# A change to a kernel

A Trainium2 kernel in Tile. Each change is traced through the code before it is run; then its result is given, and at the end why.

## The reference

~~~python
import numpy as np
def setup_inputs():
    batch, m, k, n = 16, 512, 1024, 768
    return {
        "x": np.random.randn(batch, m, k).astype(np.float32),
        "w1": np.random.randn(k, n).astype(np.float32),
        "w2": np.random.randn(k, n).astype(np.float32),
    }
def reference(x: np.ndarray, w1: np.ndarray, w2: np.ndarray) -> np.ndarray:
    y1 = np.matmul(x, w1)
    y2 = np.matmul(x, w2)
    return (np.tanh(y1) * y2).astype(np.float32)
import numpy as _np_drawn
_drawn = setup_inputs
def setup_inputs():
    _np_drawn.random.seed(238801550)
    return _drawn()
~~~

## The kernel

This version passes the check below.

~~~python
from contextlib import ExitStack
import concourse.bass as bass
import concourse.tile as tile
from concourse import mybir
from concourse._compat import with_exitstack
ACT = mybir.ActivationFunctionType
ALU = mybir.AluOpType
@with_exitstack
def kernel_body(
    ctx: ExitStack,
    tc: tile.TileContext,
    x: bass.AP,
    w1: bass.AP,
    w2: bass.AP,
    out: bass.AP,
):
    nc = tc.nc
    P = 128
    B, M, K = x.shape
    _, N = w1.shape
    BM = B * M
    KO = K // P
    KH = KO // 2
    MT = BM // P
    Q = N // 2
    CH = 256
    NC = N // CH
    HEAD = 6
    PAIRS = (MT - HEAD) // 2
    bf16 = mybir.dt.bfloat16
    f16 = mybir.dt.float16
    f32 = mybir.dt.float32
    i32 = mybir.dt.int32
    xf = x.flatten_outer_dims().rearrange("(mt p) k -> mt p k", p=P)
    of = out.flatten_outer_dims().rearrange("(mt p) n -> mt p n", p=P)
    wr = [w.rearrange("(ko ki) n -> ki ko n", ki=P) for w in (w1, w2)]
    pool = lambda name, bufs: ctx.enter_context(tc.tile_pool(name=name, bufs=bufs))
    once = pool("once", 1)
    xfpool = pool("xf", 4)
    xhpool = pool("xh", 4)
    xtpool = pool("xt", 8)
    spool = pool("s", 3)
    htpool = pool("ht", 2)
    opool = pool("o", 4)
    smpool = pool("sm", 4)
    pspool = ctx.enter_context(tc.tile_pool(name="ps", bufs=1, space=bass.MemoryType.PSUM))
    banks = [pspool.tile([P, 512], f32, name=f"bank{i}") for i in range(8)]
    pin = tc.keep_in_program_order
    head_stack = ExitStack()
    head = head_stack.enter_context(tc.tile_pool(name="head", bufs=1, side="right"))
    w_f = [head.tile([P, KO, N], f32, name=f"wf{t}") for t in range(2)]
    w_b = [head.tile([P, NC, 2, CH], bf16, name=f"wb{k}") for k in range(KO)]
    asum_w = once.tile([P, 2, KO], f32, name="asum_w")
    junk = once.tile([P, K], bf16, name="junk")
    ones = once.tile([P, P], f32, name="ones")
    wt = [{n: (head if n == "b12" else once).tile([P, KH, Q], f16, name=f"{n}_{t}") for n in ("b11", "b12", "b21", "b22", "t1", "t2", "t3", "t4")}
          for t in range(2)]
    pin(nc.vector.memset(ones, 1.0))
    hx = {}
    def load_head_x(mt):
        x_b = xhpool.tile([P, K], bf16, tag="xh", name="x_b")
        pin(nc.gpsimd.dma_start(x_b, xf[mt]))
        xT = xtpool.tile([P, KO, P], bf16, tag="xT", name="xTb")
        pin(nc.sync.dma_start_transpose(xT, x_b))
        hx[mt] = xT
    def load_w(t, k):
        pin(nc.sync.dma_start(w_f[t][:, k, :], wr[t][:, k, :]))
    def prep_w(t, k):
        pin(nc.vector.tensor_copy(w_b[k][:, :, t, :], w_f[t][:, k, :].rearrange("p (c j) -> p c j", j=CH)))
        pin(nc.scalar.activation(junk[:, :N], w_f[t][:, k, :], ACT.Abs, accum_out=asum_w[:, t, k:k + 1]))
    xs = {}
    xts = {}
    pair_sum = {}
    pair_p = {}
    pair_r = {}
    def load_x(mt):
        t = xfpool.tile([P, K], f32, tag="xf", name="x_f")
        pin(nc.gpsimd.dma_start(t, xf[mt]))
        xs[mt] = t
    def abs_x(i, h):
        if h == 0:
            pair_sum[i] = smpool.tile([P, 2], f32, tag="asum", name="asum")
        pin(nc.scalar.activation(junk, xs[HEAD + 2 * i + h], ACT.Abs, accum_out=pair_sum[i][:, h:h + 1]))
    def powers(total, n, tag):
        p = smpool.tile([P, n], f32, tag=tag, name=tag)
        pin(nc.vector.tensor_scalar(p.bitcast(i32), total.bitcast(i32), 0x7F800000, None, ALU.bitwise_and))
        pin(nc.vector.tensor_scalar(p, p, 2.0 ** -100, 2.0 ** 100, ALU.max, ALU.min))
        r = smpool.tile([P, n], f32, tag=tag + "r", name=tag + "r")
        pin(nc.vector.reciprocal(r, p))
        return p, r
    def scale_x(i):
        pair_p[i], pair_r[i] = powers(pair_sum[i], 2, "p")
    def cast_x(i, h):
        mt = HEAD + 2 * i + h
        xh = xhpool.tile([P, K], f16, tag="xh", name="x_h")
        pin(nc.vector.tensor_scalar(xh, xs.pop(mt), pair_r[i][:, h:h + 1], 2.0 ** 12, ALU.mult, ALU.mult))
        xT = xtpool.tile([P, KO, P], f16, tag="xT", name="xT")
        pin(nc.sync.dma_start_transpose(xT, xh))
        xts[mt] = xT
    st = {}
    def blocks(i):
        u, l = xts.pop(HEAD + 2 * i), xts.pop(HEAD + 2 * i + 1)
        st[i, "a11"], st[i, "a12"] = u[:, :KH, :], u[:, KH:, :]
        st[i, "a21"], st[i, "a22"] = l[:, :KH, :], l[:, KH:, :]
    def s_block(i, n):
        s = spool.tile([P, KH, P], f16, tag=n, name=n)
        a, b, op = {"s1": ("a21", "a22", ALU.add), "s2": ("s1", "a11", ALU.subtract),
                    "s3": ("a11", "a21", ALU.subtract), "s4": ("a12", "s2", ALU.subtract)}[n]
        pin(nc.vector.tensor_tensor(s, st[i, a], st[i, b], op))
        st[i, n] = s
    rs = {}
    def out_scales(i, h):
        r = smpool.tile([P, 2], f32, tag=f"out_r{h}", name="out_r")
        pin(nc.vector.tensor_scalar(r, w_inv, pair_p[i][:, h:h + 1], None, ALU.mult))
        rs[i, h] = r
    PRODUCTS = {"p1": ("a11", "b11"), "p2": ("a12", "b21"), "p3": ("s4", "b22"), "p4": ("a22", "t4"),
                "p5": ("s1", "t1"), "p6": ("s2", "t2"), "p7": ("s3", "t3")}
    def product(i, t, n, bank, start, stop):
        a, b = PRODUCTS[n]
        for k in range(KH):
            pin(nc.tensor.matmul(bank[:, :Q], st[i, a][:, k, :], wt[t][b][:, k, :],
                                 start=start and k == 0, stop=stop and k == KH - 1,
                                 skip_group_check=True))
    for mt in range(2):
        load_head_x(mt)
    load_w(0, 0)
    load_w(1, 0)
    for mt in range(2, 4):
        load_head_x(mt)
    for k in range(1, KO):
        for t in range(2):
            load_w(t, k)
    for mt in range(4, HEAD):
        load_head_x(mt)
    for mt in range(HEAD, HEAD + 4):
        load_x(mt)
    for k in range(KO):
        for t in range(2):
            prep_w(t, k)
    ho = {}
    def head_mm(bank, mt, k, c):
        pin(nc.tensor.matmul(bank, hx[mt][:, k, :], w_b[k][:, c, :, :].rearrange("p h j -> p (h j)"),
                             start=k == 0, stop=k == KO - 1))
    def head_finish(bank, mt, c):
        if mt not in ho:
            ho[mt] = opool.tile([P, N], f32, tag="o", name="o")
        t1 = htpool.tile([P, CH], f32, tag="th", name="th")
        pin(nc.scalar.activation(t1[:, :CH], bank[:, :CH], ACT.Tanh))
        pin(nc.vector.tensor_tensor(ho[mt][:, c * CH:(c + 1) * CH], t1[:, :CH], bank[:, CH:], ALU.mult))
    for k in range(KO):
        for mt in range(4):
            for c in range(2):
                head_mm(banks[2 * mt + c], mt, k, c)
    tot = smpool.tile([P, 2], f32, tag="tot", name="tot")
    pin(nc.vector.tensor_reduce(tot, asum_w, mybir.AxisListType.X, ALU.add))
    for c in range(2):
        head_finish(banks[c], 0, c)
    pin(nc.tensor.matmul(banks[0][:, :2], ones, tot, start=True, stop=True))
    tot_all = smpool.tile([P, 2], f32, tag="tot", name="tot")
    pin(nc.vector.tensor_copy(tot_all, banks[0][:, :2]))
    w_p, w_r = powers(tot_all, 2, "wp")
    w_inv = once.tile([P, 2], f32, name="w_inv")
    pin(nc.vector.tensor_scalar(w_inv, w_p, 2.0 ** -24, None, ALU.mult))
    w_scale = once.tile([P, 2], f32, name="w_scale")
    pin(nc.vector.tensor_scalar(w_scale, w_r, 2.0 ** 12, None, ALU.mult))
    for mt in range(1, 4):
        for c in range(2):
            head_finish(banks[2 * mt + c], mt, c)
    for mt in range(4):
        for k in range(KO):
            head_mm(banks[1 + mt], mt, k, 2)
        head_finish(banks[1 + mt], mt, 2)
        pin(nc.sync.dma_start(of[mt], ho.pop(mt)))
    def cast_w(t, n, eng):
        kh, nh = int(n[1]) - 1, int(n[2]) - 1
        src = w_f[t][:, kh * KH:(kh + 1) * KH, nh * Q:(nh + 1) * Q]
        if eng == "dve":
            pin(nc.vector.tensor_scalar(wt[t][n], src, w_scale[:, t:t + 1], None, ALU.mult))
        else:
            pin(nc.scalar.activation(wt[t][n], src, ACT.Copy, scale=w_scale[:, t:t + 1]))
    def t_block(t, n):
        a, b = {"t1": ("b12", "b11"), "t2": ("b22", "t1"), "t3": ("b22", "b12"), "t4": ("b21", "t2")}[n]
        pin(nc.vector.tensor_tensor(wt[t][n], wt[t][a], wt[t][b], ALU.subtract))
    for i in range(2):
        for h in range(2):
            abs_x(i, h)
        scale_x(i)
        for h in range(2):
            cast_x(i, h)
    for n in ("b11", "b12", "b21", "b22"):
        cast_w(1, n, "act")
    for n in ("b11", "b12"):
        cast_w(0, n, "dve")
    t_block(0, "t1")
    for n in ("b21", "b22"):
        cast_w(0, n, "dve")
    for n in ("t2", "t3", "t4"):
        t_block(0, n)
    for mt in range(4, HEAD):
        for c in range(NC):
            b = banks[(3 * mt + c) % 8]
            for k in range(KO):
                head_mm(b, mt, k, c)
            head_finish(b, mt, c)
        pin(nc.sync.dma_start(of[mt], ho.pop(mt)))
    for n in ("t1", "t2", "t3", "t4"):
        t_block(1, n)
    head_stack.close()
    cpool = ctx.enter_context(tc.tile_pool(name="c", bufs=2, side="right", reuse_waits="tile"))
    tpool = ctx.enter_context(tc.tile_pool(name="t", bufs=2, side="right", reuse_waits="tile"))
    events = []
    def at(time, fn, *args):
        events.append((time, len(events), fn, args))
    UNITS = 2 * PAIRS
    ub = {}
    outs = {}
    tanhs = {}
    def op_seed(u):
        pin(nc.scalar.activation(ub[u]["b"][:, :Q], ub[u]["a"][:, :Q], ACT.Copy))
    def copy_out(u, bank, name):
        c = cpool.tile([P, Q], f32, tag=name, name=name)
        pin(nc.scalar.activation(c, ub[u][bank][:, :Q], ACT.Copy))
        ub[u][name] = c
    def add_out(u, bank, other, name):
        c = cpool.tile([P, Q], f32, tag=name, name=name)
        pin(nc.vector.tensor_tensor(c, ub[u][bank][:, :Q], ub[u][other], ALU.add))
        ub[u][name] = c
    def final(u, src, h, q, last):
        i, t = divmod(u, 2)
        v = ub[u][src][:, :Q]
        if t == 0:
            th = tpool.tile([P, Q], f32, tag=f"th{h}{q}", name="th")
            pin(nc.scalar.activation(th, v, ACT.Tanh, scale=rs[i, h][:, 0:1]))
            tanhs[i, h, q] = th
        else:
            if (i, h) not in outs:
                outs[i, h] = opool.tile([P, N], f32, tag="o", name="o")
            o = outs[i, h]
            pin(nc.vector.scalar_tensor_tensor(o[:, q * Q:(q + 1) * Q], v, rs[i, h][:, 1:2],
                                               tanhs.pop((i, h, q)), ALU.mult, ALU.mult))
            if last:
                pin(nc.sync.dma_start(of[HEAD + 2 * i + h], o))
    def begin(u):
        ub[u] = {"a": banks[u % 2], "b": banks[2 + u % 2], "d": banks[4 + u % 2]}
    for u in range(UNITS):
        i, t = divmod(u, 2)
        z = 7 * u
        at(z - 6.5, begin, u)
        at(z - 6, product, i, t, "p1", 0, True, False)
        at(z - 5, op_seed, u)
        at(z - 3, product, i, t, "p5", 2, True, False)
        at(z - 2, copy_out, u, "d", "s5")
        at(z - 2, product, i, t, "p2", 0, False, True)
        at(z - 1, final, u, "a", 0, 0, False)
        at(z, product, i, t, "p6", 1, False, False)
        at(z + 1, copy_out, u, "b", "u2")
        at(z + 2, product, i, t, "p3", 2, False, True)
        at(z + 3, add_out, u, "d", "u2", "c12")
        at(z + 3, product, i, t, "p7", 1, False, False)
        at(z + 4, add_out, u, "b", "s5", "c22")
        at(z + 4.5, final, u, "c12", 0, 1, True)
        at(z + 5.5, final, u, "c22", 1, 1, False)
        at(z + 6, product, i, t, "p4", 1, False, True)
        at(z + 7, final, u, "b", 1, 0, True)
    for i in range(PAIRS):
        z = 14 * i - 6
        for h in range(2):
            at(z - 1.4 + 0.1 * h, out_scales, i, h)
        at(z - 7, blocks, i)
        for j, n in enumerate(("s1", "s2", "s3", "s4")):
            at(z - 6.5 + 1.3 * j, s_block, i, n)
        if i >= 2:
            for h in range(2):
                at(z - 42 + 4 * h, load_x, HEAD + 2 * i + h)
                at(z - 30 + 4 * h, abs_x, i, h)
            at(z - 25, scale_x, i)
            for h in range(2):
                at(z - 24 + 4 * h, cast_x, i, h)
    real = product
    def product(i, t, n, which, start, stop):
        u = 2 * i + t
        real(i, t, n, ub[u]["abd"[which]], start, stop)
    for _, _, fn, args in sorted(events, key=lambda e: e[:2]):
        (product if fn is real else fn)(*args)
_INS = ['x', 'w1', 'w2']
_OUTS = [((16, 512, 768), 'float32')]
def kernel(**inputs):
    import numpy as _np
    import concourse.bacc as _bacc
    import concourse.tile as _tile
    from concourse import mybir as _mybir
    from concourse.bass_utils import run_bass_kernel_spmd as _run
    nc = _bacc.Bacc("TRN2", target_bir_lowering=False, num_devices=1)
    arrays, args = {}, []
    for name in _INS:
        a = _np.ascontiguousarray(inputs[name])
        if a.dtype.kind in "iu":
            a = a.astype(_np.int64)
        arrays[f"in_{name}_dram"] = a
        args.append(nc.dram_tensor(f"in_{name}_dram", a.shape, _mybir.dt.from_np(a.dtype), kind="ExternalInput").ap())
    for i, (shape, dtype) in enumerate(_OUTS):
        dt = _mybir.dt.from_np(_np.dtype(dtype))
        args.append(nc.dram_tensor(f"out_{i}_dram", shape, dt, kind="ExternalOutput").ap())
    with _tile.TileContext(nc) as tc:
        kernel_body(tc, *args)
    r = _run(nc, [arrays], core_ids=[0])
    got = tuple(r.results[0][f"out_{i}_dram"] for i in range(len(_OUTS)))
    return got[0]
~~~

## The check

Each version is built for the chip and then run in the instruction-level simulator with its race detector on. The run must end, and the outputs must be finite and agree with the reference within bounds. A version can fail by a data race, a semaphore race, a deadlock, NaN or inf, wrong values, a read of memory that it has not written, or a refusal by the build. The simulator fills memory that was never written with NaN and refuses most reads of bytes that still belong to an earlier tile. Tile gives a tile its slot at its first write; tiles of one tag take their slots in the order in which the code first writes them, while other ready work may be reordered; a deadlock over slots is found when the kernel is built.

## Change 1, to the kernel above

~~~diff
--- before.py
+++ after.py
@@ -3,6 +3,7 @@
 import concourse.tile as tile
 from concourse import mybir
 from concourse._compat import with_exitstack
+from concourse.masks import make_identity
 ACT = mybir.ActivationFunctionType
 ALU = mybir.AluOpType
 @with_exitstack
@@ -36,12 +37,12 @@
     wr = [w.rearrange("(ko ki) n -> ki ko n", ki=P) for w in (w1, w2)]
     pool = lambda name, bufs: ctx.enter_context(tc.tile_pool(name=name, bufs=bufs))
     once = pool("once", 1)
-    xfpool = pool("xf", 4)
+    xfpool = pool("xf", 7)
     xhpool = pool("xh", 4)
-    xtpool = pool("xt", 8)
+    xtpool = pool("xt", 10)
+    htpool = pool("ht", 2)
+    hopool = pool("ho", 3)
     spool = pool("s", 3)
-    htpool = pool("ht", 2)
-    opool = pool("o", 4)
     smpool = pool("sm", 4)
     pspool = ctx.enter_context(tc.tile_pool(name="ps", bufs=1, space=bass.MemoryType.PSUM))
     banks = [pspool.tile([P, 512], f32, name=f"bank{i}") for i in range(8)]
@@ -50,24 +51,94 @@
     head = head_stack.enter_context(tc.tile_pool(name="head", bufs=1, side="right"))
     w_f = [head.tile([P, KO, N], f32, name=f"wf{t}") for t in range(2)]
     w_b = [head.tile([P, NC, 2, CH], bf16, name=f"wb{k}") for k in range(KO)]
-    asum_w = once.tile([P, 2, KO], f32, name="asum_w")
-    junk = once.tile([P, K], bf16, name="junk")
+    asum_w = once.tile([P, 2, KO + 1], f32, name="asum_w")
+    junk = once.tile([P, 2 * K], bf16, name="junk")
     ones = once.tile([P, P], f32, name="ones")
-    wt = [{n: (head if n == "b12" else once).tile([P, KH, Q], f16, name=f"{n}_{t}") for n in ("b11", "b12", "b21", "b22", "t1", "t2", "t3", "t4")}
+    ident = once.tile([P, P], bf16, name="ident")
+    wt = [{n: (head if n == "b12" else once).tile([P, KH, Q], f16, name=f"{n}_{t}")
+           for n in ("b11", "b12", "b21", "b22", "t1", "t2", "t3", "t4")}
           for t in range(2)]
-    pin(nc.vector.memset(ones, 1.0))
-    hx = {}
+    make_identity(nc, ident)
+    nc.gpsimd.memset(ones, 1.0)
+    events = []
+    def at(time, fn, *args):
+        events.append((time, len(events), fn, args))
+    def emit():
+        for _, _, fn, args in sorted(events, key=lambda e: e[:2]):
+            fn(*args)
+        events.clear()
+    WA = 2 * CH
+    hf, hb, hx, ho = {}, {}, {}, {}
     def load_head_x(mt):
-        x_b = xhpool.tile([P, K], bf16, tag="xh", name="x_b")
-        pin(nc.gpsimd.dma_start(x_b, xf[mt]))
-        xT = xtpool.tile([P, KO, P], bf16, tag="xT", name="xTb")
-        pin(nc.sync.dma_start_transpose(xT, x_b))
-        hx[mt] = xT
-    def load_w(t, k):
-        pin(nc.sync.dma_start(w_f[t][:, k, :], wr[t][:, k, :]))
-    def prep_w(t, k):
-        pin(nc.vector.tensor_copy(w_b[k][:, :, t, :], w_f[t][:, k, :].rearrange("p (c j) -> p c j", j=CH)))
-        pin(nc.scalar.activation(junk[:, :N], w_f[t][:, k, :], ACT.Abs, accum_out=asum_w[:, t, k:k + 1]))
+        hf[mt] = xfpool.tile([P, K], f32, tag="xf", name="x_f")
+        pin(nc.sync.dma_start(hf[mt], xf[mt]))
+    def cast_head_x(mt):
+        hb[mt] = xhpool.tile([P, K], bf16, tag="xh", name="x_b")
+        pin(nc.vector.tensor_copy(hb[mt], hf.pop(mt)))
+    def pe_transpose(mt, bank):
+        b = bank.bitcast(bf16)
+        for k in range(KO):
+            pin(nc.tensor.transpose(b[:, k * P:(k + 1) * P], hb[mt][:, k * P:(k + 1) * P], ident))
+    def evacuate(mt, bank):
+        hx[mt] = xtpool.tile([P, KO, P], bf16, tag="xT", name="xTb")
+        pin(nc.vector.tensor_copy(hx[mt].rearrange("p k m -> p (k m)"), bank.bitcast(bf16)))
+    def dma_transpose_head(mt):
+        hx[mt] = xtpool.tile([P, KO, P], bf16, tag="xT", name="xTb")
+        pin(nc.sync.dma_start_transpose(hx[mt], hb[mt]))
+    def load_wa(t, k):
+        pin(nc.sync.dma_start(w_f[t][:, k, :WA], wr[t][:, k, :WA]))
+    def load_wb(t):
+        pin(nc.sync.dma_start(w_f[t][:, :, WA:], wr[t][:, :, WA:]))
+    def cast_wa(t, k):
+        pin(nc.vector.tensor_copy(w_b[k][:, :2, t, :], w_f[t][:, k, :WA].rearrange("p (c j) -> p c j", j=CH)))
+    def cast_wb(t, k):
+        pin(nc.vector.tensor_copy(w_b[k][:, 2, t, :], w_f[t][:, k, WA:]))
+    def abs_wa(t, k):
+        pin(nc.scalar.activation(junk[:, :WA], w_f[t][:, k, :WA], ACT.Abs, accum_out=asum_w[:, t, k:k + 1]))
+    def abs_wb(t):
+        if t == 0:
+            pin(nc.scalar.activation(junk.rearrange("p (k j) -> p k j", j=CH), w_f[t][:, :, WA:], ACT.Abs,
+                                     accum_out=asum_w[:, t, KO:]))
+        else:
+            pin(nc.vector.tensor_reduce(asum_w[:, t, KO:], w_f[t][:, :, WA:], mybir.AxisListType.XY,
+                                        ALU.add, apply_absolute_value=True))
+    def head_mm(bank, mt, k, c):
+        pin(nc.tensor.matmul(bank, hx[mt][:, k, :], w_b[k][:, c, :, :].rearrange("p h j -> p (h j)"),
+                             start=k == 0, stop=k == KO - 1))
+    def head_tanh(bank, mt, c):
+        if mt not in ho:
+            ho[mt] = hopool.tile([P, N], f32, tag="o", name="o")
+        t1 = htpool.tile([P, CH], f32, tag="th", name="th")
+        pin(nc.scalar.activation(t1, bank[:, :CH], ACT.Tanh))
+        hf[mt, c] = t1
+    def head_mul(bank, mt, c):
+        pin(nc.vector.tensor_tensor(ho[mt][:, c * CH:(c + 1) * CH], hf.pop((mt, c)), bank[:, CH:], ALU.mult))
+    def head_store(mt):
+        pin(nc.sync.dma_start(of[mt], ho.pop(mt)))
+    ws = {}
+    def sum_w_partitions():
+        ws["tot"] = smpool.tile([P, 2], f32, tag="tot", name="tot")
+        pin(nc.vector.tensor_reduce(ws["tot"], asum_w, mybir.AxisListType.X, ALU.add))
+    def sum_w_all(bank):
+        pin(nc.tensor.matmul(bank[:, :2], ones, ws["tot"], start=True, stop=True))
+    def scale_w(bank):
+        tot = smpool.tile([P, 2], f32, tag="tot", name="tot")
+        pin(nc.vector.tensor_copy(tot, bank[:, :2]))
+        p, r = powers(tot, 2, "wp")
+        ws["inv"] = once.tile([P, 2], f32, name="w_inv")
+        pin(nc.vector.tensor_scalar(ws["inv"], p, 2.0 ** -24, None, ALU.mult))
+        ws["scale"] = once.tile([P, 2], f32, name="w_scale")
+        pin(nc.vector.tensor_scalar(ws["scale"], r, 2.0 ** 12, None, ALU.mult))
+    def cast_w(t, n, eng):
+        kh, nh = int(n[1]) - 1, int(n[2]) - 1
+        src = w_f[t][:, kh * KH:(kh + 1) * KH, nh * Q:(nh + 1) * Q]
+        if eng == "dve":
+            pin(nc.vector.tensor_scalar(wt[t][n], src, ws["scale"][:, t:t + 1], None, ALU.mult))
+        else:
+            pin(nc.scalar.activation(wt[t][n], src, ACT.Copy, scale=ws["scale"][:, t:t + 1]))
+    def t_block(t, n):
+        a, b = {"t1": ("b12", "b11"), "t2": ("b22", "t1"), "t3": ("b22", "b12"), "t4": ("b21", "t2")}[n]
+        pin(nc.vector.tensor_tensor(wt[t][n], wt[t][a], wt[t][b], ALU.subtract))
     xs = {}
     xts = {}
     pair_sum = {}
@@ -75,12 +146,12 @@
     pair_r = {}
     def load_x(mt):
         t = xfpool.tile([P, K], f32, tag="xf", name="x_f")
-        pin(nc.gpsimd.dma_start(t, xf[mt]))
+        pin(nc.sync.dma_start(t, xf[mt]))
         xs[mt] = t
     def abs_x(i, h):
         if h == 0:
             pair_sum[i] = smpool.tile([P, 2], f32, tag="asum", name="asum")
-        pin(nc.scalar.activation(junk, xs[HEAD + 2 * i + h], ACT.Abs, accum_out=pair_sum[i][:, h:h + 1]))
+        pin(nc.scalar.activation(junk[:, :K], xs[HEAD + 2 * i + h], ACT.Abs, accum_out=pair_sum[i][:, h:h + 1]))
     def powers(total, n, tag):
         p = smpool.tile([P, n], f32, tag=tag, name=tag)
         pin(nc.vector.tensor_scalar(p.bitcast(i32), total.bitcast(i32), 0x7F800000, None, ALU.bitwise_and))
@@ -111,7 +182,7 @@
     rs = {}
     def out_scales(i, h):
         r = smpool.tile([P, 2], f32, tag=f"out_r{h}", name="out_r")
-        pin(nc.vector.tensor_scalar(r, w_inv, pair_p[i][:, h:h + 1], None, ALU.mult))
+        pin(nc.vector.tensor_scalar(r, ws["inv"], pair_p[i][:, h:h + 1], None, ALU.mult))
         rs[i, h] = r
     PRODUCTS = {"p1": ("a11", "b11"), "p2": ("a12", "b21"), "p3": ("s4", "b22"), "p4": ("a22", "t4"),
                 "p5": ("s1", "t1"), "p6": ("s2", "t2"), "p7": ("s3", "t3")}
@@ -121,167 +192,144 @@
             pin(nc.tensor.matmul(bank[:, :Q], st[i, a][:, k, :], wt[t][b][:, k, :],
                                  start=start and k == 0, stop=stop and k == KH - 1,
                                  skip_group_check=True))
-    for mt in range(2):
-        load_head_x(mt)
-    load_w(0, 0)
-    load_w(1, 0)
-    for mt in range(2, 4):
-        load_head_x(mt)
-    for k in range(1, KO):
-        for t in range(2):
-            load_w(t, k)
-    for mt in range(4, HEAD):
-        load_head_x(mt)
-    for mt in range(HEAD, HEAD + 4):
-        load_x(mt)
+    x_due = (4.5, 7.0, 10.0, 13.0)
+    w_due = [6.0, 8.5, 11.5, 14.5, 16.0, 17.5, 19.0, 20.5]
+    for mt in range(4):
+        at(-2 + x_due[mt] / 100, load_head_x, mt)
+        at(x_due[mt], cast_head_x, mt)
+        at(x_due[mt] + 0.7, pe_transpose, mt, banks[6 + mt % 2])
+        at(x_due[mt] + 1.2, evacuate, mt, banks[6 + mt % 2])
     for k in range(KO):
         for t in range(2):
-            prep_w(t, k)
-    ho = {}
-    def head_mm(bank, mt, k, c):
-        pin(nc.tensor.matmul(bank, hx[mt][:, k, :], w_b[k][:, c, :, :].rearrange("p h j -> p (h j)"),
-                             start=k == 0, stop=k == KO - 1))
-    def head_finish(bank, mt, c):
-        if mt not in ho:
-            ho[mt] = opool.tile([P, N], f32, tag="o", name="o")
-        t1 = htpool.tile([P, CH], f32, tag="th", name="th")
-        pin(nc.scalar.activation(t1[:, :CH], bank[:, :CH], ACT.Tanh))
-        pin(nc.vector.tensor_tensor(ho[mt][:, c * CH:(c + 1) * CH], t1[:, :CH], bank[:, CH:], ALU.mult))
-    for k in range(KO):
+            at(-2 + w_due[k] / 100 + t / 1000, load_wa, t, k)
+            at(w_due[k] + 0.1 * t, cast_wa, t, k)
+            at(w_due[k] + 0.1 * t, abs_wa, t, k)
         for mt in range(4):
+            due = max(w_due[k] + 0.4, x_due[mt] + 2.0)
             for c in range(2):
-                head_mm(banks[2 * mt + c], mt, k, c)
-    tot = smpool.tile([P, 2], f32, tag="tot", name="tot")
-    pin(nc.vector.tensor_reduce(tot, asum_w, mybir.AxisListType.X, ALU.add))
-    for c in range(2):
-        head_finish(banks[c], 0, c)
-    pin(nc.tensor.matmul(banks[0][:, :2], ones, tot, start=True, stop=True))
-    tot_all = smpool.tile([P, 2], f32, tag="tot", name="tot")
-    pin(nc.vector.tensor_copy(tot_all, banks[0][:, :2]))
-    w_p, w_r = powers(tot_all, 2, "wp")
-    w_inv = once.tile([P, 2], f32, name="w_inv")
-    pin(nc.vector.tensor_scalar(w_inv, w_p, 2.0 ** -24, None, ALU.mult))
-    w_scale = once.tile([P, 2], f32, name="w_scale")
-    pin(nc.vector.tensor_scalar(w_scale, w_r, 2.0 ** 12, None, ALU.mult))
-    for mt in range(1, 4):
+                at(due + 0.01 * k + 0.001 * mt, head_mm, banks[2 * mt + c], mt, k, c)
+    for t in range(2):
+        at(-1.7 + t / 1000, load_wb, t)
+        for k in range(KO):
+            at(22.5 + 1.5 * t + 0.05 * k, cast_wb, t, k)
+        at(23.5 + t, abs_wb, t)
+    for mt in range(4, HEAD):
+        at(-1.6 + mt / 1000, load_head_x, mt)
+        at(26.8 + 0.1 * mt, cast_head_x, mt)
+        at(27 + 0.1 * mt, dma_transpose_head, mt)
+    for mt in range(4):
         for c in range(2):
-            head_finish(banks[2 * mt + c], mt, c)
-    for mt in range(4):
+            at(22 + mt + 0.5 * c, head_tanh, banks[2 * mt + c], mt, c)
+            at(22.2 + mt + 0.5 * c, head_mul, banks[2 * mt + c], mt, c)
         for k in range(KO):
-            head_mm(banks[1 + mt], mt, k, 2)
-        head_finish(banks[1 + mt], mt, 2)
-        pin(nc.sync.dma_start(of[mt], ho.pop(mt)))
-    def cast_w(t, n, eng):
-        kh, nh = int(n[1]) - 1, int(n[2]) - 1
-        src = w_f[t][:, kh * KH:(kh + 1) * KH, nh * Q:(nh + 1) * Q]
-        if eng == "dve":
-            pin(nc.vector.tensor_scalar(wt[t][n], src, w_scale[:, t:t + 1], None, ALU.mult))
-        else:
-            pin(nc.scalar.activation(wt[t][n], src, ACT.Copy, scale=w_scale[:, t:t + 1]))
-    def t_block(t, n):
-        a, b = {"t1": ("b12", "b11"), "t2": ("b22", "t1"), "t3": ("b22", "b12"), "t4": ("b21", "t2")}[n]
-        pin(nc.vector.tensor_tensor(wt[t][n], wt[t][a], wt[t][b], ALU.subtract))
-    for i in range(2):
-        for h in range(2):
-            abs_x(i, h)
-        scale_x(i)
-        for h in range(2):
-            cast_x(i, h)
-    for n in ("b11", "b12", "b21", "b22"):
-        cast_w(1, n, "act")
-    for n in ("b11", "b12"):
-        cast_w(0, n, "dve")
-    t_block(0, "t1")
-    for n in ("b21", "b22"):
-        cast_w(0, n, "dve")
-    for n in ("t2", "t3", "t4"):
-        t_block(0, n)
+            at(25 + 1.7 * mt + 0.2 * k, head_mm, banks[2 * mt], mt, k, 2)
+        at(26.8 + 1.7 * mt, head_tanh, banks[2 * mt], mt, 2)
+        at(27 + 1.7 * mt, head_mul, banks[2 * mt], mt, 2)
+        at(29 + 1.7 * mt, head_store, mt)
+    at(25.5, sum_w_partitions)
+    at(27, sum_w_all, banks[7])
+    at(27.5, scale_w, banks[7])
+    for j, n in enumerate(("b22", "b21")):
+        at(28 + 1.6 * j, cast_w, 0, n, "act")
+    for j, n in enumerate(("b11", "b12")):
+        at(28 + 0.9 * j, cast_w, 0, n, "dve")
+    for j, n in enumerate(("t1", "t3", "t2", "t4")):
+        at(30 + 0.9 * j, t_block, 0, n)
+    for j, n in enumerate(("b11", "b12", "b22", "b21")):
+        at(33.3 + 1.6 * j, cast_w, 1, n, "act")
+    for j, n in enumerate(("t1", "t3", "t2", "t4")):
+        at((37, 38.6, 39, 40.2)[j], t_block, 1, n)
     for mt in range(4, HEAD):
         for c in range(NC):
-            b = banks[(3 * mt + c) % 8]
+            bank = banks[(1, 3, 5, 7, 0, 2)[3 * (mt - 4) + c]]
+            due = 32 + 5.2 * (mt - 4) + 1.73 * c
             for k in range(KO):
-                head_mm(b, mt, k, c)
-            head_finish(b, mt, c)
-        pin(nc.sync.dma_start(of[mt], ho.pop(mt)))
-    for n in ("t1", "t2", "t3", "t4"):
-        t_block(1, n)
-    head_stack.close()
-    cpool = ctx.enter_context(tc.tile_pool(name="c", bufs=2, side="right", reuse_waits="tile"))
-    tpool = ctx.enter_context(tc.tile_pool(name="t", bufs=2, side="right", reuse_waits="tile"))
-    events = []
-    def at(time, fn, *args):
-        events.append((time, len(events), fn, args))
+                at(due + 0.2 * k, head_mm, bank, mt, k, c)
+            at(due + 1.9, head_tanh, bank, mt, c)
+            at(due + 2.3, head_mul, bank, mt, c)
+        at(due + 3.5, head_store, mt)
+    SLOT = 0.65
+    ORIGIN = 46.5
     UNITS = 2 * PAIRS
+    cpool, tpool, opool = [], [], []
     ub = {}
     outs = {}
     tanhs = {}
     def op_seed(u):
         pin(nc.scalar.activation(ub[u]["b"][:, :Q], ub[u]["a"][:, :Q], ACT.Copy))
     def copy_out(u, bank, name):
-        c = cpool.tile([P, Q], f32, tag=name, name=name)
+        c = cpool[0].tile([P, Q], f32, tag=name, name=name)
         pin(nc.scalar.activation(c, ub[u][bank][:, :Q], ACT.Copy))
         ub[u][name] = c
     def add_out(u, bank, other, name):
-        c = cpool.tile([P, Q], f32, tag=name, name=name)
+        c = cpool[0].tile([P, Q], f32, tag=name, name=name)
         pin(nc.vector.tensor_tensor(c, ub[u][bank][:, :Q], ub[u][other], ALU.add))
         ub[u][name] = c
-    def final(u, src, h, q, last):
+    def final(u, src, h, q):
         i, t = divmod(u, 2)
         v = ub[u][src][:, :Q]
         if t == 0:
-            th = tpool.tile([P, Q], f32, tag=f"th{h}{q}", name="th")
+            th = tpool[0].tile([P, Q], f32, tag=f"th{h}{q}", name="th")
             pin(nc.scalar.activation(th, v, ACT.Tanh, scale=rs[i, h][:, 0:1]))
             tanhs[i, h, q] = th
         else:
             if (i, h) not in outs:
-                outs[i, h] = opool.tile([P, N], f32, tag="o", name="o")
+                outs[i, h] = opool[0].tile([P, N], f32, tag="o", name="o")
             o = outs[i, h]
             pin(nc.vector.scalar_tensor_tensor(o[:, q * Q:(q + 1) * Q], v, rs[i, h][:, 1:2],
                                                tanhs.pop((i, h, q)), ALU.mult, ALU.mult))
-            if last:
-                pin(nc.sync.dma_start(of[HEAD + 2 * i + h], o))
+    def store(i, h):
+        pin(nc.sync.dma_start(of[HEAD + 2 * i + h], outs.pop((i, h))))
     def begin(u):
         ub[u] = {"a": banks[u % 2], "b": banks[2 + u % 2], "d": banks[4 + u % 2]}
+    def steady_pools():
+        head_stack.close()
+        for store_in, name, bufs in ((cpool, "c", 2), (tpool, "t", 2), (opool, "o", 4)):
+            store_in.append(ctx.enter_context(
+                tc.tile_pool(name=name, bufs=bufs, side="right", reuse_waits="tile")))
+    def slot(z):
+        return ORIGIN + SLOT * z
+    def unit_product(u, n, which, start, stop):
+        product(u // 2, u % 2, n, ub[u][which], start, stop)
     for u in range(UNITS):
         i, t = divmod(u, 2)
         z = 7 * u
-        at(z - 6.5, begin, u)
-        at(z - 6, product, i, t, "p1", 0, True, False)
-        at(z - 5, op_seed, u)
-        at(z - 3, product, i, t, "p5", 2, True, False)
-        at(z - 2, copy_out, u, "d", "s5")
-        at(z - 2, product, i, t, "p2", 0, False, True)
-        at(z - 1, final, u, "a", 0, 0, False)
-        at(z, product, i, t, "p6", 1, False, False)
-        at(z + 1, copy_out, u, "b", "u2")
-        at(z + 2, product, i, t, "p3", 2, False, True)
-        at(z + 3, add_out, u, "d", "u2", "c12")
-        at(z + 3, product, i, t, "p7", 1, False, False)
-        at(z + 4, add_out, u, "b", "s5", "c22")
-        at(z + 4.5, final, u, "c12", 0, 1, True)
-        at(z + 5.5, final, u, "c22", 1, 1, False)
-        at(z + 6, product, i, t, "p4", 1, False, True)
-        at(z + 7, final, u, "b", 1, 0, True)
+        at(slot(z - 6.5), begin, u)
+        at(slot(z - 6), unit_product, u, "p1", "a", True, False)
+        at(slot(z - 5), op_seed, u)
+        at(slot(z - 3), unit_product, u, "p5", "d", True, False)
+        at(slot(z - 2), copy_out, u, "d", "s5")
+        at(slot(z - 2), unit_product, u, "p2", "a", False, True)
+        at(slot(z - 1), final, u, "a", 0, 0)
+        at(slot(z), unit_product, u, "p6", "b", False, False)
+        at(slot(z + 1), copy_out, u, "b", "u2")
+        at(slot(z + 2), unit_product, u, "p3", "d", False, True)
+        at(slot(z + 3), add_out, u, "d", "u2", "c12")
+        at(slot(z + 3), unit_product, u, "p7", "b", False, False)
+        at(slot(z + 4), add_out, u, "b", "s5", "c22")
+        at(slot(z + 4.5), final, u, "c12", 0, 1)
+        at(slot(z + 5.5), final, u, "c22", 1, 1)
+        at(slot(z + 6), unit_product, u, "p4", "b", False, True)
+        at(slot(z + 7), final, u, "b", 1, 0)
+        if t == 1:
+            at(slot(z + 7), store, i, 0)
+            at(slot(z + 9.5), store, i, 1)
     for i in range(PAIRS):
         z = 14 * i - 6
         for h in range(2):
-            at(z - 1.4 + 0.1 * h, out_scales, i, h)
-        at(z - 7, blocks, i)
+            at(slot(z - 1.4 + 0.1 * h), out_scales, i, h)
+        at(slot(z - 7), blocks, i)
         for j, n in enumerate(("s1", "s2", "s3", "s4")):
-            at(z - 6.5 + 1.3 * j, s_block, i, n)
-        if i >= 2:
-            for h in range(2):
-                at(z - 42 + 4 * h, load_x, HEAD + 2 * i + h)
-                at(z - 30 + 4 * h, abs_x, i, h)
-            at(z - 25, scale_x, i)
-            for h in range(2):
-                at(z - 24 + 4 * h, cast_x, i, h)
-    real = product
-    def product(i, t, n, which, start, stop):
-        u = 2 * i + t
-        real(i, t, n, ub[u]["abd"[which]], start, stop)
-    for _, _, fn, args in sorted(events, key=lambda e: e[:2]):
-        (product if fn is real else fn)(*args)
+            at(slot(z - 5.5 + 1.3 * j), s_block, i, n)
+        for h in range(2):
+            early = -1.5 + 0.1 * i if i < 2 else 0
+            at(early or slot(z - 54 + 4 * h), load_x, HEAD + 2 * i + h)
+            at(max(slot(z - 36 + 4 * h), 30 + 1.2 * h + 0.1 * i), abs_x, i, h)
+        at(max(slot(z - 31), 32 + 0.1 * i), scale_x, i)
+        for h in range(2):
+            at(max(slot(z - 30 + 4 * h), 32 + h + 0.1 * i), cast_x, i, h)
+    at(slot(-2.2), steady_pools)
+    emit()
 _INS = ['x', 'w1', 'w2']
 _OUTS = [((16, 512, 768), 'float32')]
 def kernel(**inputs):
~~~

### Trace

1. The diff, hunk by hunk.
 - It imports `make_identity`.
 - Pools: `xf` 4 to 7, `xt` 8 to 10, `ht` moved, new `ho` with 3 buffers, `o` removed from the left side.
 - `once`: `asum_w` gets a ninth column, `junk` doubles, and `ident` is new. `ones` is now set on GpSimd.
 - The head functions are rewritten: x loads on the sync queue, a vector cast, TensorE transposes through banks 6 and 7 for tiles 0..3, and weights loaded as columns 0..511 (`load_wa`) and 512..767 (`load_wb`).
 - `load_x`, `abs_x` and `out_scales` change queue, slice and name.
 - Head and steady state go into one timed event list. `steady_pools` closes `head` and opens `c`, `t` and `o` on the right.
 - Stores become separate events.

2. Space, in bytes per partition.
 - `once`: `asum_w` 96 (72 padded), `junk` 4096, `ones` 512, `ident` 256, 14 weight blocks of 3072 = 43008, `w_inv` and `w_scale` 64. Sum 48032.
 - `xf` 28672, `xh` 8192, `xt` 20480, `ht` 2048, `ho` 9216, `s` 12288, `sm` 8 tags x 4 x 32 = 1024. The left side sums to 129952.
 - `head`: 49152 + 24576 + 6144 = 79872. The total is 209824.
 - The Trainium skill's SBUF page puts the usable size at about 208 KiB, which is 212992, so 3168 bytes remain. The later right-side pools need 36864, less than `head`. Space closes.

3. Transposes. `bank.bitcast(bf16)` is [128, 1024], and eight blocks of 128 columns fill exactly 2 KiB. Input, identity and output are bf16, and every run is even and aligned. `evacuate` copies all 1024 columns to `"p k m -> p (k m)"`, so block k holds x transposed for k. `ident` is written by `make_identity` before any read in the code. Operands are legal.

4. Is bank 6 or 7 still holding a transpose when tile 3 accumulates there? Evacuations are emitted at 5.7, 8.2, 11.2 and 14.2. Tile 3's first `head_mm` is at max(6.4, 15.0) = 15.003, with `start=k == 0`. Its k = 1, 2, 3 follow at 15.013, 15.023 and 15.033, and k = 4 at 16.443. For tile 0, k = 0 is at 6.5, after evacuation at 5.7 and casts at 6.0 and 6.1. The order of emission is sound.

5. Weight sums. `abs_wa` fills columns 0..7 by 20.6, and `abs_wb` fills column 8 at 23.5 (ScalarE, 8 x 256 = 2048 elements into `junk`) and 24.5 (`tensor_reduce` over XY). `sum_w_partitions` at 25.5 reads 9 columns, all written. `sum_w_all` takes bank 7 at 27, after tile 3's c = 1 multiply at 25.7. Third-chunk casts run from 22.5 to 24.35, ahead of their first matmul at 25. These close.

6. `xf` slots: ten loads are emitted at negative times against 7 slots. The eighth (tile 7) needs x tile 0's slot, released by `cast_head_x(0)`, the first vector cast at 4.5. That cast needs only load 0, already ahead on the sync queue. No cycle arises here. `xh`: `hb[4]` at 27.2 needs `hb[0]`, last read by the transposes at 5.2.

7. `ho` slots. The pool line is `hopool = pool("ho", 3)`, with one tag `"o"`. `head_tanh` makes the tile when `mt not in ho`, but its first write is in `head_mul`: `tensor_tensor(ho[mt][:, c * CH:(c + 1) * CH], ...)`. The first two chunks are emitted at `22.2 + mt + 0.5 * c`, and the third at `27 + 1.7 * mt`. The store is at `29 + 1.7 * mt`.
 - Tile 0: multiplies at 22.2, 22.7 and 27.0; store 29.0.
 - Tile 1: 23.2, 23.7 and 28.7; store 30.7.
 - Tile 2: 24.2, 24.7 and 30.4; store 32.4.
 - Tile 3: 25.2, 25.7 and 32.1; store 34.1.

8. Does some tile give back a slot before 25.2? Tiles 0, 1 and 2 take the three slots at 22.2, 23.2 and 24.2. Tile 3's first write at 25.2 asks for a fourth. The earliest release is tile 0's, which follows `head_store(0)` at 29.0, and that store reads all 768 columns, among them chunk 2 from the multiply at 27.0.

9. Can the multiply at 27.0 run ahead of the one at 25.2? Both are `pin(nc.vector.tensor_tensor(...))`, and `pin = tc.keep_in_program_order`. `emit` sorts by time, so the vector order has tile 3's chunk 0 first. It waits for a slot that only tile 0's store frees, which waits for tile 0's chunk 2, which is behind it on the same engine. The cycle closes. In the old code `o` had 4 buffers, and tiles 0..3 were all open in the same way before any third chunk; 4 was exactly enough.

10. Remaining places.
 - Seeds: bank 2 was last written by tile 5's c = 2 full-width matmuls (read out at 42.96) before `op_seed(0)` at 43.25, and bank 3 by tile 4's c = 1. Each chain opens with `start` and covers 512 columns, so the written bits are set when p6 accumulates.
 - Bank 0: the last head read at 41.23 precedes p1 at 42.6.
 - `steady_pools` at 45.07 precedes the first `cpool` use at 45.2 and follows the last head store at 44.16. `b12` is last read by `t_block(1, "t3")` at 38.6.
 - `powers` and `product` are defined before `emit()` runs.

11. Weighing. Space, transposes, sums and bank order close. The `ho` cycle depends on no timing: three slots, four tiles open, and a pinned vector queue. It should be met at the build, when slots are scheduled, before any value is computed. The forecast is a deadlock over the slots of `ho`.

Verdict before the run: it deadlocks (chance of passing: 3 in 100).

### Result

The version deadlocked.

~~~text
DeadlockException: Deadlock detected!
Tile o_350 (needed by I-354, InstTensorTensor from kernel.py::115) is waiting for a slot of tag 'o' (without tag= or offset=, a tile's tag is its name) of pool 'ho' (bufs=3); all of that tag's slots are held by o_310, o_325, o_334.
Tile th_369 (needed by I-370, InstActivation from kernel.py::112) is waiting for a slot of tag 'th' (without tag= or offset=, a tile's tag is its name) of pool 'ht' (bufs=2); all of that tag's slots are held by th_351, th_356.
If the tiles on a line above must be live at the same time, raise bufs= for their tag or give some of them another tag.
  line 352, in kernel: with _tile.TileContext(nc) as tc:
~~~

## Trying a fix

Steps 7 to 9 found this. The refused `o_350` (I-354) is tile 3's first multiply, at 25.2; `o_310`, `o_325` and `o_334` are tiles 0 to 2, filling the 3 buffers of `ho`. Behind it, `th_369` is tile 0's third tanh, blocked by `th_351` and `th_356`.

~~~diff
--- before.py
+++ after.py
@@ -42,5 +42,5 @@
     xtpool = pool("xt", 10)
     htpool = pool("ht", 2)
-    hopool = pool("ho", 3)
+    hopool = pool("ho", 4)
     spool = pool("s", 3)
     smpool = pool("sm", 4)
~~~

Four slots hold tiles 0 to 3, so the multiply at 25.2 proceeds and frees its tanh slot. Tiles 4 and 5 first write at 34.3 and 39.5, after stores emitted at 29.0 and 30.7. The buffer adds 3072 bytes: 209824 becomes 212896, only 96 below 212992. An uncounted reservation could exceed that. Otherwise the event order holds no further slot cycle, so passing is likely. Chance of passing: 86 in 100.

The patched version was refused by the build.

~~~text
ValueError: Not enough space for pool "head" with 78 kb per partition, max_allocated=0 in MemoryType.SB. There was 77.9375 kb per partition left
  Pool allocated at kernel.py:51
  line 353, in kernel: kernel_body(tc, *args)
~~~

### A second try, on top of the first

The first cause stands untested: the patch fell short in space, and the build stopped before scheduling slots. `head` needs 78 kb, 79872 bytes; 77.9375 kb, 79808 bytes, remained. It is 64 bytes short. With the fourth `ho` buffer the left pools count 133024, so the room is 212832, not step 2's 212992: its total overlooked 160 bytes. The patch's `hopool` line set this off. This repair keeps four `ho` buffers and must save 64 bytes elsewhere. `smpool` has 8 tags of 32-byte slots in 4 buffers; three save 256. Its longest-lived tile is p: pair i writes it at slot 14i - 37, and pair i - 3 last reads its own at 14i - 49.3. Three slots therefore suffice, and the deeper `xf` and `xt` pools stay as changed.

~~~diff
--- before.py
+++ after.py
@@ -44,5 +44,5 @@
     hopool = pool("ho", 4)
     spool = pool("s", 3)
-    smpool = pool("sm", 4)
+    smpool = pool("sm", 3)
     pspool = ctx.enter_context(tc.tile_pool(name="ps", bufs=1, space=bass.MemoryType.PSUM))
     banks = [pspool.tile([P, 512], f32, name=f"bank{i}") for i in range(8)]
~~~

The total falls from 212896 to 212640, 192 bytes inside the room of 212832 that the message implies. The new risk is a slot cycle in `sm`. For p, each request follows the needed release in emission order; asum ends at `scale_x`, pr at the casts, out_r0 and out_r1 overlap for two pairs, and tot has two tiles. The four `ho` slots should then clear the first deadlock, though scheduling may reveal another fault. Chance of passing: 90 in 100.

The patched version passed the check.

The run confirms that the four `ho` slots end the deadlock and that three buffers in `sm` pay for the fourth; the patched version was not run on a chip. The patch cures the fault for the check. It gives up one spare buffer per `sm` tag, and leaves the slack for p tiles at zero. The message shows the missing 64 bytes; whether the 160 uncounted bytes are a reservation or padding remains open.

## Why change 1 failed

The deciding rule comes from the first message: a first write waits while all slots of its tag are held, so a tag needs a slot for each of its tiles open at once in pinned order where the release of every held slot waits for work that is behind that write on the same engine. Before the change, `opool = pool("o", 4)` protected these lines. The second run adds a rule of space: a pool takes, for each tag, its largest padded tile times `bufs`, and left and right pools that are open together share one room.

On a chip. The build stops while the instructions are being ordered, so no program exists and nothing reaches a chip.

The trace in hindsight. Steps 7 to 9 decided it and hold. Step 9 names the cycle through the vector order; the first message adds the strand through `ht`, which the trace did not follow. Step 2's sum closes for three `ho` buffers, but its remainder of 3168 bytes is 160 too high by the second message: 3008 were left, 64 less than a fourth buffer takes. The deadlock alone settled nothing about transposes, sums and banks. The patched version, which differs in two pool sizes, ran those lines in the simulator and passed.

To carry over. When a change gives some tiles a new pool or reorders their stores, count at each first write, in pinned order, how many tiles of that tag still have a use to come, the new one included. Compare the largest count with `bufs`, and check the bytes left before adding a buffer.
